# A change to a kernel

A Trainium2 kernel in raw Bass. Each change is traced through the code before it is run; then its result is given, and at the end why.

## The inputs

From the reference program:

~~~python
D_MODEL = 1024
BATCH = 1
SEQ = 512
DEPTH = 1
GRID_W = 64
CTX_LEN = 256
NA_HEADS = 8
NA_HEAD_DIM = 64
NA_WIDTH = NA_HEADS * NA_HEAD_DIM
NA_KH = 8
NA_KW = 16
NA_QB_W = 16
NA_KB_W = NA_QB_W + NA_KW
NA_NCB = GRID_W // NA_QB_W
HG_HEADS = 4
HG_DK = 128
HG_WIDTH = HG_HEADS * HG_DK
HG_CHUNK = 64
MIX_WIDTH = NA_WIDTH + HG_WIDTH
IN_COLS = 3 * NA_WIDTH + 5 * HG_WIDTH
PEER_HEADS = 8
PEER_NKEYS = 128
PEER_EXPERTS = PEER_NKEYS * PEER_NKEYS
PEER_TOPK = 16
PEER_DQ = 256
PEER_BLOCK = 128
N_MOD = 6
EPS = 1e-6
SB_HEADS = 8
SB_HEAD_DIM = 64
SB_WIDTH = SB_HEADS * SB_HEAD_DIM
MLA_HEADS = 8
MLA_NOPE_DIM = 64
MLA_ROPE_DIM = 32
MLA_V_DIM = 64
MLA_Q_RANK = 384
MLA_KV_RANK = 256
MLA_WIDTH = MLA_HEADS * MLA_V_DIM
MLA_QK_DIM = MLA_NOPE_DIM + MLA_ROPE_DIM
Q_BLOCK = 128
ROPE_BASE = 10000.0
SPLITS = (SB_WIDTH, SB_WIDTH, SB_WIDTH, SB_WIDTH,
          MLA_Q_RANK, MLA_KV_RANK, MLA_ROPE_DIM, MLA_WIDTH,
          D_MODEL, D_MODEL)
IN_WIDTH = int(sum(SPLITS))
def setup_inputs(seed=0):
    out = dict(first_inputs(seed))
    for name, value in second_inputs(seed + 1).items():
        if name != "x":
            out[name + "_2"] = value
    return out
def setup_inputs(seed=0):
    import zlib
    import numpy as np
    out = dict(_drawn_inputs(seed))
    spreads = {}
    factors = {'ctx': 2.833,
     'b_mod': 5.407,
     'norm1': 5.118,
     'norm2': 3.796,
     'na_rpb': 8.0,
     'hg_lb': 5.201,
     'hg_norm': 6.613,
     'b_ada_2': 8.0,
     'norm_gain_2': 8.0,
     'q_norm_gain_2': 8.0,
     'w_uq_2': 6.682,
     'kv_norm_gain_2': 8.0,
     'w_ukv_2': 3.224,
     'w_branch_b_2': 3.332,
     'final_norm_gain_2': 2.773}
    for name, (base, spread) in spreads.items():
        noise = np.random.default_rng([zlib.crc32(name.encode()), seed]).standard_normal(out[name].shape)
        drawn = base * np.exp(spread * noise) if base else spread * noise
        out[name] = jnp.asarray(drawn.astype(out[name].dtype))
    for name, factor in factors.items():
        out[name] = (out[name] * factor).astype(out[name].dtype)
    return out
~~~

## The kernel

This version passes the check below. Parts that the changes do not touch are left out, as marked.

~~~python
from contextlib import ExitStack
import numpy as np
import concourse.bass as bass
from concourse import mybir
F32 = mybir.dt.float32
F32R = mybir.dt.float32r
U32 = mybir.dt.uint32
BF16 = mybir.dt.bfloat16
I32 = mybir.dt.int32
ALU = mybir.AluOpType
ACT = mybir.ActivationFunctionType
AX = mybir.AxisListType
P = 128
D = 1024
T = 512
C = 256
KT = D // P
# ... lines 18 to 20 left out
HG = 4
EPS = 1e-6
# ... lines 23 to 25 left out
CHUNK = 512
SLOTS = 2
EXPERT_TILES = 2
# ... lines 29 to 40 left out
def col(k, name, a=0, b=None):
    start, count = COL[name]
    return k.cols[:, start + a:start + (count if b is None else b)]
# ... lines 44 to 49 left out
TOKEN_CHUNKS = ("in2", "in6")
PIECES1 = [(name, i) for name, n, _ in PIECE_ORDER for i in range(n)]
RAW1, PIECE1 = 3, KT * P
SQUARES_BEFORE, NORMS_BEFORE, TILES_BEFORE, PIECES_BEFORE = 3, 2, 2 * KT, len(PIECES1)
# ... lines 54 to 60 left out
    def __init__(self, first, last, tokens, kind, dest, N, tile=None):
        self.first, self.last, self.tokens, self.kind, self.dest, self.N = first, last, tokens, kind, dest, N
        self.tile = tile
def chain(eng, k):
    def link(ins):
        k.links += 1
        ins.then_inc(k.linked, 1)
        eng.wait_ge(k.linked, k.links)
    return link
def phase_project(k):
    nc, ps = k.nc, k.ps
    with ExitStack() as ctx:
        def sb(name, shape, dt=F32):
            return ctx.enter_context(nc.sbuf_tensor(name, shape, dt))
        highs, lows = sb("w1_high", [P, 2, PIECE1], F32R), sb("w1_low", [P, 2, PIECE1], F32R)
        h_high, h_low = sb("h1_high", [P, KT, T], F32R), sb("h1_low", [P, KT, T], F32R)
# ... lines 77 to 96 left out
        squares = [tiles(flat(k.kT)[:, 0:2048], T), tiles(flat(k.raws)[:, 0:2048], T), tiles(flat(k.kT)[:, 0:2048], C)]
# ... lines 98 to 216 left out
        def _(pool):
            pool.memset(k.ones[:], 1.0).then_inc(consts, 1)
# ... lines 219 to 223 left out
        def _(dve):
# ... lines 225 to 228 left out
            dve.tensor_tensor(lbt[:, 0, :], lb0, lbt[:, 2, :], ALU.subtract).then_inc(lbs, 1)
            dve.tensor_tensor(lbt[:, 1, :], lb1, lbt[:, 2, :], ALU.subtract).then_inc(lbs, 1)
            dve.wait_ge(sg_c, 1)
            dve.tensor_tensor(sc[:, :, 0], col(k, "c"), sgc[:, 0:8], ALU.mult).then_inc(silu_c, 1)
            dve.tensor_tensor(sc[:, :, 1], col(k, "c_ctx"), sgc[:, 8:16], ALU.mult).then_inc(silu_c, 1)
# ... lines 234 to 238 left out
            for h in range(2):
                dve.wait_ge(squared, h + 1)
                dve.tensor_reduce((rx, row_gate[:, 0:T])[h], squares[h].rearrange("p k t -> p t k"), AX.X, ALU.add).then_inc(gathered, 1)
            dve.wait_ge(squared, 3)
            dve.tensor_reduce(rc, squares[2].rearrange("p k t -> p t k"), AX.X, ALU.add).then_inc(gathered, 1)
            dve.wait_ge(summed, 1)
            dve.tensor_scalar(rx, ps[:, 5, :], 1.0 / D, EPS, ALU.mult, ALU.add).then_inc(root_in, 1)
# ... lines 246 to 250 left out
            dve.tensor_scalar(rc, ps[:, 6, 0:C], 1.0 / D, EPS, ALU.mult, ALU.add).then_inc(root_in, 1)
# ... lines 252 to 261 left out
            def h_lows(y, high, low, s, first):
                dve.wait_ge(scaled, first + KT)
                for t in range(KT):
                    dve.wait_ge(modulated, first + t + 1)
                    link(dve.tensor_scalar(y[:, t, :], y[:, t, :], a1[:, t, s:s + 1], m1[:, t, s:s + 1], ALU.mult, ALU.add))
                    dve.tensor_tensor(low[:, t, :], y[:, t, :], high[:, t, :].bitcast(F32), ALU.subtract).then_inc(lowered, 1)
# ... lines 268 to 336 left out
        def _(act):
# ... lines 338 to 341 left out
            def mod_copy(i):
                act.wait_ge(mod_mm, i + 1)
                act.activation(mod_rows[0:2, i * CHUNK:(i + 1) * CHUNK], ps[0:2, i, :], ACT.Copy).then_inc(mod_sb, 1)
            for h in range(2):
                act.wait_ge(load_x[h], 16)
                act.activation(squares[h], k.xT[:, 4 * h:4 * h + 4, :], ACT.Square).then_inc(squared, 1)
            act.wait_ge(load_c, 16)
            act.wait_ge(gathered, 1)
            act.activation(squares[2], ctxT, ACT.Square).then_inc(squared, 1)
# ... lines 351 to 353 left out
            act.activation(rx, rx, ACT.Sqrt).then_inc(root_out, 1)
            act.wait_ge(root_in, 2)
            act.activation(rc, rc, ACT.Sqrt).then_inc(root_out, 1)
            def high(p):
# ... lines 358 to 360 left out
                act.activation(highs[:, p % 2, :], raw_of(p), ACT.Copy).then_inc(raw_hi, 1)
# ... lines 362 to 375 left out
            for p in range(NP):
                if 2 < p + 2 < NP:
                    high(p + 2)
                for j in ends[p]:
# ... lines 380 to 393 left out
                    else:
                        act.activation(job.dest, src, ACT.Sigmoid if job.kind == "sigmoid" else ACT.Copy).then_inc(evac, 1)
        @block.tensor
        def _(pe):
# ... lines 398 to 415 left out
            pe.matmul(ps[:, 5, :], k.ones[:], row_gate[:, 0:T], start=False, stop=True).then_inc(summed, 1)
            mods(2)
            pe.wait_ge(gathered, 3)
            pe.matmul(ps[:, 6, 0:C], k.ones[:], rc, start=True, stop=True).then_inc(summed, 1)
# ... lines 420 to 424 left out
            def bank_free(j):
                if j >= NB:
                    pe.wait_ge(evac, j - NB + 1)
                    if jobs[j - NB].kind == "silu":
                        pe.wait_ge(gated, silu_before[j - NB])
            lowers = 0
            for p, (name, i) in enumerate(PIECES1):
                pe.wait_ge(raw_split, p + 1)
                wh, wl = highs[:, p % 2, :], lows[:, p % 2, :]
                for j in jobs_of[p]:
# ... lines 435 to 437 left out
                    h, l, base = (h_high, h_low, 0) if job.tokens == "x" else (hc_high, hc_low, KT)
                    steps = range(2 * i, 2 * i + 2) if name in TOKEN_CHUNKS else range(KT)
                    for t in steps:
# ... lines 441 to 443 left out
                        if name in TOKEN_CHUNKS:
                            cut, at_w = slice(job.tile * P, (job.tile + 1) * P), slice(t % 2 * CHUNK, (t % 2 + 1) * CHUNK)
                            last = split3(pe, ps[:, j % NB, :], (h[:, t, cut], l[:, t, cut]),
                                          (wh[:, at_w], wl[:, at_w]), t == 0, t == KT - 1)
                        else:
                            last = split3(pe, ps[:, j % NB, 0:job.N], (wh[:, t * P:(t + 1) * P], wl[:, t * P:(t + 1) * P]),
# ... lines 450 to 453 left out
                    last.then_inc(used, 1)
TABLE_AT = (16, 8, 0)
CTX_STEPS = 2
UNIT_STEPS = 11
def recurrent_steps():
# ... lines 459 to 466 stand in the diff
    WIN = ROWS * KB
    items = [(2 * hp + s, c) for hp in range(4) for c in range(NCB) for s in range(2)]
    N = len(items)
    variant = [0, 1, 1, 2]
    TILES = T // P
    LEV = 7
    HP = 2
    steps = recurrent_steps()
    SLOTS_N = N + 4
    fill = {n: [] for n in range(SLOTS_N)}
    for x, step in enumerate(steps):
        fill[min(x * (SLOTS_N - 1) // len(steps), SLOTS_N - 1)].append(step)
    with ExitStack() as ctx:
        def sb(name, shape, dt=F32, where=ctx):
            return where.enter_context(nc.sbuf_tensor(name, shape, dt))
# ... lines 482 to 485 left out
        state = sb("ctx_state", [P, 2, HG, P])
        suf = sb("suf", [P, HP, T])
        A = sb("A_diag", [P, HP * TILES, P])
        pred, toep, mask = k.pred, k.toep, k.mask
        first = k.raws[:].rearrange("p r c -> p (r c)")
        aoff = first[:, 0:12 * P].rearrange("p (h i t) -> p h i t", h=HP, i=6)
        pT = first[:, 12 * P:12 * P + 2 * T].rearrange("p (i t) -> p i t", i=2)
        kk, qd, kd = sb("kk", [P, HP, T]), sb("qd", [P, 2, HP, T]), sb("kd", [P, 2, HP, T])
# ... lines 494 to 497 left out
        turned, turned_sb, summed, stored = (k.sem("na_turned"), k.sem("na_turned_sb"), k.sem("na_pv"),
                                             k.sem("na_stored"))
        turned_c, turned_c_sb = k.sem("ctx_turned"), k.sem("ctx_turned_sb")
        state_mm, state_sb = k.sem("ctx_state_mm"), k.sem("ctx_state_sb")
        kk_ready, suf_one, q_ready, k_ready = k.sem("kk_ready"), k.sem("suf_one"), k.sem("q_ready"), k.sem("k_ready")
# ... lines 503 to 508 stand in the diff
            return 10 * unit + s
        def n_suf(unit, s):
            return 8 * unit + s
        def n_mm(unit, s, h=1):
            return 18 * unit + (2 * s + h + 1 if s <= LEV else s + 9)
        def n_cp(unit, s, h=1):
            return 16 * unit + 2 * s + h + 1
        def heads(unit):
            return slice(HP * (unit // 2), HP * (unit // 2) + HP)
# ... lines 518 to 520 left out
        def totals(pre, s, d):
# ... lines 522 to 524 left out
            return [x[:, :, at:at + 1].to_broadcast([P, HP * T // (2 * m), m]) for x in (a, b)]
# ... lines 526 to 565 left out
        def _(pe):
# ... lines 567 to 584 left out
            def values(i):
                h, c = items[i]
                pair = i // 2
                pe.wait_ge(turned_sb, i + 1)
                if i % 2 == 0 and pair:
                    pe.wait_ge(stored, pair)
# ... lines 591 to 610 left out
            def level(unit, s):
                d, H = unit % 2, HP * (unit // 2)
                if s == 0:
# ... lines 614 to 616 left out
                    elif unit % 2 == 0:
                        pe.wait_ge(rin, HP * (unit // 2))
# ... lines 619 to 650 left out
            def read_out(unit):
# ... lines 652 to 657 left out
                elif d == 0:
                    pe.wait_ge(hg_out, HP * (unit // 2))
# ... lines 660 to 674 left out
            def norms(pair):
                for h in range(HP):
                    pe.wait_ge(squares, HP * pair + h + 1)
                    pe.matmul(ps[:, 4 + h, :], k.ones[:], k.mixT[:, 4 + HP * pair + h, :], start=True,
                              stop=True).then_inc(norm_mm, 1)
            for n in range(SLOTS_N):
                if n < N:
                    scores(n)
                for kind, x, s in fill[n]:
                    if kind == "ctx":
                        context(x)
                    elif kind == "level":
# ... lines 687 to 693 stand in the diff
                if 0 <= n - 3 < N:
                    values(n - 3)
        @block.scalar
        def _(act):
            def copies(unit, s):
# ... lines 699 to 701 left out
                if s == 8:
                    if unit:
                        act.wait_ge(av, HP * unit)
                    act.activation(aoff[:, :, 0:2, :], ps[:, 4, :].rearrange("p (h i t) -> p h i t", i=2, t=P),
                                   ACT.Copy).then_inc(off_cp, 1)
                else:
                    act.activation(aoff[:, :, 2:6, :], ps[:, 4:6, :].rearrange("p h (i t) -> p h i t", t=P),
                                   ACT.Copy).then_inc(off_cp, 1)
            def squared(pair):
                for h in range(HP):
                    act.wait_ge(av, 2 * HP * pair + HP + h + 1)
                    act.activation(k.mixT[:, 4 + HP * pair + h, :], ps[:, 6 + h, :], ACT.Square).then_inc(squares, 1)
            def roots(pair):
                for h in range(HP):
                    act.wait_ge(rin, HP * pair + h + 1)
                    root = k.hq[:, HP * pair + h, :]
                    act.activation(root, root, ACT.Sqrt).then_inc(rooted, 1)
            for n in range(SLOTS_N):
# ... lines 720 to 742 left out
                if 0 <= n - 2 < N:
# ... lines 744 to 749 left out
                    act.activation(pT[:, i % 2, :], ps[:, 2, :], ACT.Copy).then_inc(turned_sb, 1)
                if 0 <= n - 3 < N and (n - 3) % 2:
                    pair = (n - 3) // 2
                    hp, c = divmod(pair, NCB)
                    act.wait_ge(summed, 2 * pair + 2)
                    act.activation(k.mixT[:, hp, :].rearrange("p (r c l) -> p c r l", r=ROWS, c=NCB)[:, c],
                                   ps[:, 3, 0:P].rearrange("p (r l) -> p r l", r=ROWS),
                                   ACT.Copy).then_inc(stored, 1)
        @block.vector
        def _(dve):
# ... lines 760 to 774 left out
            def inverse(i):
                dve.wait_ge(exped, i + 1)
                dve.reciprocal(sums[:, i, 1:2], sums[:, i, 0:1]).then_inc(recip, 1)
            def copied(unit, s):
                d = unit % 2
                for h in range(HP):
# ... lines 781 to 783 left out
                    if s == 0:
                        if unit and h == 0:
                            dve.wait_ge(av, HP * unit)
# ... lines 787 to 792 left out
            def q_free(unit, s):
# ... lines 794 to 798 left out
                elif s == 2:
                    dve.wait_ge(av, HP * unit)
                else:
                    dve.wait_ge(level_mm, n_mm(unit - 1, 9))
            def level(unit, s):
# ... lines 804 to 812 left out
                if 10 * unit + s - 1 < 2:
                    if unit == 0 and s == 1:
                        dve.wait_ge(state_mm, 2)
                    dve.tensor_tensor(q, k.hq[:, H, :], pre, ALU.mult).then_inc(q_ready, 1)
                else:
                    dve.tensor_tensor(halves(q, s, d)[1], halves(k.hq[:, H, :], s, d)[1], halves(pre, s, d)[1],
# ... lines 819 to 830 left out
            def read_out(unit):
                q_free(unit, 10)
                dve.tensor_tensor(qd[:, (10 * unit + 9) % 2], k.hq[:, heads(unit), :], k.fx[unit % 2][:, heads(unit), :],
                                  ALU.mult).then_inc(q_ready, 1)
            def norms(pair):
                for h in range(HP):
# ... lines 837 to 851 stand in the diff
                              toep[:, :, :, off:off + KB].rearrange("p a h m -> p (a h) m"),
                              mask[:, 0, :].unsqueeze(1).to_broadcast([P, ROWS * NH, KB]), ALU.add).then_inc(table, 1)
            for n in range(SLOTS_N):
                for kind, x, s in fill[n]:
                    if kind == "level":
                        level(x, s)
                    elif kind == "out":
                        read_out(x)
                if n < N:
                    item(n)
                if 0 <= n - 1 < N:
                    inverse(n - 1)
# ... lines 864 to 869 stand in the diff
GW2 = EXPERT_TILES * P
UH = 4
UNITS = (T // P) * 2 * PH // UH
DENSE = T - P
SELF = T // P - 1
BATCH = 8
BATCHES = DENSE // BATCH
PER_BLOCK = TOKEN_BLOCK // BATCH
# ... lines 878 to 883 stand in the diff
def unit_step(u):
    return OUT_G + 2 + 2 * u if u < 4 else OUT_G + 10 + 9 * (u - 4) // 4
def pick_step(n):
    if n < 44:
        return PICK_AT + (SPREAD_AT - PICK_AT) * n // 44
    if n < 106:
# ... lines 890 to 895 left out
def split3(pe, out, weights, moving, start, stop):
    (wh, wl), (mh, ml) = weights, moving
    pe.matmul(out, wh, mh, start=start, stop=False)
    pe.matmul(out, wh, ml, start=False, stop=False)
    return pe.matmul(out, wl, mh, start=False, stop=stop)
def phase_peer(k):
    nc, ps = k.nc, k.ps
    TT = T // P
    HH = 2 * PH
    UP = UH // 2
    GE = EXPERT_TILES
    TB = TOKEN_BLOCK
    OUT_T, WQ_T = GE * OUT_G, GE * WQ_G
    with ExitStack() as ctx:
        def sb(name, shape, dt=F32, where=ctx):
            return where.enter_context(nc.sbuf_tensor(name, shape, dt))
        h_high, h_low = sb("h_high", [P, KT, T], F32R), sb("h_low", [P, KT, T], F32R)
        u_raw = [k.u_first, sb("u_second", [P, KT * GW2])]
        u_high, u_low = sb("u_high", [P, 2, KT * GW2], F32R), sb("u_low", [P, 2, KT * GW2], F32R)
# ... lines 915 to 921 left out
        with ExitStack() as up:
            qp = sb("peer_q", [P, HH, T], where=up)
            sel = sb("peer_sel", [P, TT, 3, PH * TOPK], where=up)
            rest = up.enter_context(ExitStack())
            keys = sb("peer_keysT", [P, HH, NKEYS], where=rest)
            s_sb = sb("peer_s", [P, 3, UH, NKEYS], where=rest)
            s_cut = sb("peer_s_cut", [P, UH, NKEYS], where=rest)
            cand = sb("peer_cand", [P, UP, TOPK * TOPK], where=rest)
            pick = sb("peer_pick", [P, 2, UP * TOPK, TOPK], where=rest)
            top = sb("peer_top", [P, TT, PH, TOPK], where=rest)
            val = sb("peer_val", [P, UH, TOPK], where=rest)
            ind, indf = sb("peer_ind", [P, UH, TOPK], U32, where=rest), sb("peer_indf", [P, UH, TOPK], where=rest)
            pos, half = sb("peer_pos", [P, UP * TOPK], U32, where=rest), sb("peer_half", [P, 2, UP * TOPK], U32, where=rest)
            small, io16 = sb("peer_small", [P, 2, TT, PH], where=rest), sb("io16", [P, TOPK], I32, where=rest)
            rest.close()
            gs = sb("gates_sb", [P, 2, NKEYS, TB], where=up)
        with ExitStack() as spread:
            ones_of = sb("one_hots", [P, 2, 2, BATCH // 2, P, 2], BF16, where=spread)
            gated = sb("gated_one_hots", [P, 2, 3, BATCH // 2, P, 2], BF16, where=spread)
            gateT = sb("gateT", [P, 2, DENSE], where=spread)
            selT = sb("selT", [P, 5, DENSE], BF16, where=spread)
        v_raw = sb("v_raw", [P, 2, GE, D])
        v_high, v_low = sb("v_high", [P, 2, GE, D], F32R), sb("v_low", [P, 2, GE, D], F32R)
        w = sb("weighted", [P, 2, GE, DENSE])
        w_high, w_low = sb("w_high", [P, 2, GE, DENSE], F32R), sb("w_low", [P, 2, GE, DENSE], F32R)
# ... lines 947 to 952 stand in the diff
        resid = k.sem("c_resid")
        u_in, u_hi, u_split, u_mm, u_ev = k.u_in, k.w_highs, k.w_split, k.sem("u_mm"), k.sem("u_evac")
        h_hi, h_split, keys_in = k.h_highs, k.h_lows, k.sem("peer_keys_loaded")
        s_mm, s_ready, s_used = k.sem("peer_s_mm"), k.sem("peer_s_ready"), k.sem("peer_s_used")
        io_ready, shifted, exped, selected = k.sem("io_ready"), k.sem("top_shifted"), k.sem("top_exp"), k.sem("selected")
# ... lines 958 to 967 left out
        v = k.dram["peer_v"].rearrange("(g j p) d -> g p j d", p=P, j=GE)
        gates = k.gates.rearrange("p n (g j) t -> g p n (j t)", j=2 * GE)
# ... lines 970 to 991 left out
        def _(sp):
            def spill(g):
                for j in range(GE):
                    x = GE * g + j
                    sp.wait_ge(u_ev, x - OUT_T + 1)
                    sp.dma_start(gelu[g - OUT_G - WQ_G][:, j, :], gel[:, x % 4, :]).then_inc(spilled[x % 4], 16)
            written = 0
            for g in range(GROUPS):
                if g >= 2:
                    sp.wait_ge(u_split, PIECES_BEFORE + g - 1)
                if g:
                    sp.dma_start(u_raw[g % 2][:], raw_of(g)).then_inc(u_in[g % 2], 16)
# ... lines 1004 to 1025 left out
            sp.wait_ge(u_split, OUT_PIECES + WQ_G + U_G - 1)
# ... lines 1027 to 1030 left out
            sp.wait_ge(u_split, OUT_PIECES + WQ_G + U_G)
            gate_pair(1)
            spill(GROUPS - 1)
            for r in range(4):
                sp.wait_ge(spilled[r], 16 * ((PIECES_BEFORE + GE * U_G) // 4))
# ... lines 1036 to 1041 left out
        def _(pool):
# ... lines 1043 to 1045 left out
            pool.tensor_copy(iota[:], io_int[:].unsqueeze(2).to_broadcast([P, P, 2])).then_inc(io_ready, 1)
            def rows_by_index(n, table, total):
                if total >= PICKS and total % RING == 4 and total < PICKS + RING:
                    pool.wait_ge(row_used, PICKS)
                elif total >= RING:
                    pool.wait_ge(row_used, total - RING + 1)
# ... lines 1052 to 1057 stand in the diff
                    if x == 0:
                        pool.wait_ge(u_split, OUT_PIECES)
                    pool.tensor_tensor(u_low[:, x % 2], u_raw[x % 2][:], u_high[:, x % 2].bitcast(F32),
                                       ALU.subtract).then_inc(u_split, 1)
                for n in picks_at[x + OUT_G]:
                    if n == 0:
# ... lines 1064 to 1069 left out
        def _(pe):
            def bank_free(x):
                if 4 <= x < 4 + OUT_T:
                    pe.wait_ge(resid, x - 3)
                elif x >= 4 + OUT_T:
                    pe.wait_ge(u_ev, x - 4 - OUT_T + 1)
            def square_sum(t):
                pe.wait_ge(e_sq, SQUARES_BEFORE + t + 1)
                return pe.matmul(ps[:, 7, :], k.ones[:], squares[:, t, :], start=t == 0, stop=t == KT - 1)
            def scores(u):
# ... lines 1080 to 1085 left out
                for i in range(UH):
                    h = UH * c + i
                    last = pe.matmul(ps[:, 4 + u % 3, i * P:(i + 1) * P], qp[:, h, tt * P:(tt + 1) * P], keys[:, h, :],
                                     start=True, stop=True)
                last.then_inc(s_mm, 1)
            def spread(m):
                pe.wait_ge(built, m + 1)
                for x, bank in gate_banks(m):
                    if x >= 4:
                        pe.wait_ge(evac, x - 3)
                    for i in range(4):
                        pair, j = divmod(x % 2 * 4 + i, 2)
                        for part in range(3):
# ... lines 1099 to 1118 stand in the diff
                s = g - OUT_G
                if g == OUT_G + 1:
                    for t in range(KT):
                        cut = ps[:, 4 + t // 4, t % 4 * P:(t % 4 + 1) * P]
                        pe.matmul(cut, h_high[:, t, DENSE:T].bitcast(F32), k.ident[:], start=True, stop=False)
                        last = pe.matmul(cut, h_low[:, t, DENSE:T].bitcast(F32), k.ident[:], start=False, stop=True)
                    last.then_inc(h_turned, 1)
                if g == OUT_G + 2:
# ... lines 1127 to 1135 left out
                pe.wait_ge(u_split, OUT_PIECES + s + 1)
                for j in range(GE):
                    x = GE * g + j
# ... lines 1139 to 1141 left out
                    for t in range(KT):
                        if x == OUT_T:
                            pe.wait_ge(h_split, OUT_TILES + t + 1)
                        cut = slice(t * GW2 + j * P, t * GW2 + (j + 1) * P)
# ... lines 1146 to 1148 left out
                    last.then_inc(u_mm, 1)
            def down(g):
# ... lines 1151 to 1153 left out
                for n in range(KT):
                    if g == 0 and n < 4:
                        pe.wait_ge(u_ev, WQ_T + GE * U_G - 3 + n)
                    for j in range(GE):
                        cut = slice(n * P, (n + 1) * P)
# ... lines 1159 to 1170 left out
            for t in range(KT):
                pe.wait_ge(f_squared, 2 * t + 1)
                pe.matmul(ps[:, 0, :], k.ones[:], squares_1[:, t, :], start=t == 0, stop=t == KT - 1)
            pe.wait_ge(f_added, 1)
            pe.matmul(ps[:, 1, :], k.ones[:], squares_2[:, 0, :], start=True, stop=True)
        @block.scalar
        def _(act):
            def high(x):
                g = x + OUT_G
                act.wait_ge(u_in[g % 2], 16 * (g // 2 + 1))
                if g >= 2:
                    act.wait_ge(u_mm, GE * (g - 1))
                act.activation(u_high[:, x % 2], u_raw[x % 2][:], ACT.Copy).then_inc(u_hi, 1)
            def high_v(g):
                act.wait_ge(v_in[g % 2], 16 * (g // 2 + 1))
                if g >= 2:
                    act.wait_ge(v_mm, g - 1)
                act.activation(v_high[:, g % 2], v_raw[:, g % 2], ACT.Copy).then_inc(v_hi, 1)
# ... lines 1189 to 1198 stand in the diff
                if t in (1, 3, 5):
                    high((t + 3) // 2 - OUT_G)
            act.wait_ge(e_eps, NORMS_BEFORE + 1)
            act.activation(rt[:], rt[:], ACT.Sqrt).then_inc(e_root, 1)
            for t in range(KT):
                act.wait_ge(e_y, TILES_BEFORE + t + 1)
                act.activation(h_high[:, t, :], full[:, t, :], ACT.Identity, bias=k.mod[:, 24 + t:25 + t]).then_inc(h_hi, 1)
            high(1)
            for g in range(OUT_G, GROUPS):
                for u in units_at[g]:
# ... lines 1209 to 1211 left out
                    act.activation(s_sb[:, u % 3], ps[:, 4 + u % 3, :].rearrange("p (h n) -> p h n", n=NKEYS),
                                   ACT.Copy).then_inc(s_ready, 1)
                if g == OUT_G + 1:
                    act.wait_ge(h_turned, 1)
                    act.activation(h_tok[:], ps[:, 4:6, :].rearrange("p b t -> p (b t)"), ACT.Copy).then_inc(h_tokens, 1)
# ... lines 1217 to 1222 left out
                if g == TURN_AT:
                    for tt in range(SELF):
# ... lines 1225 to 1227 left out
                        act.activation(gateT[:, 0, tt * P:(tt + 1) * P], ps[:, 4 + tt, 2 * P:3 * P],
                                       ACT.Copy).then_inc(turned_sb, 1)
                for j in range(GE):
                    x = GE * g + j
                    for m in batches_at(g, j):
# ... lines 1233 to 1235 left out
                        for y, bank in gate_banks(m):
                            act.wait_ge(mixed, y + 1)
                            t0 = first * BATCH + y % 2 * 4
                            act.activation(gs[:, block_no % 2].rearrange("p a t -> p t a")[:, t0:t0 + 4, :],
                                           ps[:, bank, :].rearrange("p (t a) -> p t a", a=NKEYS), ACT.Copy).then_inc(evac, 1)
# ... lines 1241 to 1244 left out
                    act.wait_ge(u_mm, x + 1)
                    if x < OUT_T + WQ_T:
                        act.activation(qp[:, x - OUT_T, :], ps[:, x % 4, :], ACT.Copy).then_inc(u_ev, 1)
                    else:
                        n = x - OUT_T - WQ_T
                        if n >= 4:
                            act.wait_ge(spilled[x % 4], 16 * (PIECES_BEFORE // 4 + n // 4))
                        act.activation(gel[:, x % 4, :], ps[:, x % 4, 0:DENSE], ACT.Gelu).then_inc(u_ev, 1)
                if g + 2 < GROUPS:
                    high(g + 2 - OUT_G)
# ... lines 1255 to 1259 left out
            for t in range(KT):
                act.wait_ge(e_resid, t + 1)
                act.activation(squares_1[:, t, :], k.xT[:, t, :], ACT.Square).then_inc(f_squared, 1)
                if t == 0:
                    act.wait_ge(v_split, U_G)
                act.activation(squares_2[:, t, :], k.xT[:, t, :], ACT.Square,
                               scale=col(k, "norm_f", t, t + 1)).then_inc(f_squared, 1)
        @block.vector
        def _(dve):
            link = chain(dve, k)
            link(dve.scalar_tensor_tensor(a2[:], k.mod[:, 32:40], 1.0, col(k, "norm2"), ALU.add, ALU.mult))
            def low_out(g):
# ... lines 1272 to 1282 stand in the diff
                    dve.wait_ge(k.load_x[n // 4], 32)
# ... lines 1284 to 1289 stand in the diff
            dve.wait_ge(e_root, NORMS_BEFORE + 1)
            link(dve.reciprocal(rt[:], rt[:]))
            def h_lows(t):
                dve.wait_ge(h_hi, OUT_TILES + t + 1)
                dve.scalar_tensor_tensor(h_low[:, t, :], full[:, t, :], k.mod[:, 24 + t:25 + t],
                                         h_high[:, t, :].bitcast(F32), ALU.add, ALU.subtract).then_inc(h_split, 1)
            for t in range(KT):
                dve.scalar_tensor_tensor(full[:, t, :], k.xT[:, t, :], a2[:, t:t + 1], rt[:], ALU.mult, ALU.mult).then_inc(e_y, 1)
# ... lines 1298 to 1352 left out
            def shift(tts, n):
                g = sel[:, tts, 2, :].rearrange("p t (h c) -> p t h c", h=PH)
                size = [P, tts.stop - tts.start, PH, TOPK]
                dve.tensor_tensor(g, top[:, tts], top[:, tts, :, 0:1].to_broadcast(size), ALU.subtract).then_inc(shifted, 1)
# ... lines 1357 to 1374 left out
            def low_u(x):
                dve.wait_ge(u_hi, OUT_PIECES + x + 1)
                dve.wait_ge(u_split, OUT_PIECES + x)
                dve.tensor_tensor(u_low[:, x % 2], u_raw[x % 2][:], u_high[:, x % 2].bitcast(F32), ALU.subtract)\
                   .then_inc(u_split, 1)
# ... lines 1380 to 1409 left out
            def low_w(g):
                dve.wait_ge(w_hi, g + 1)
                dve.tensor_tensor(w_low[:, g % 2], w[:, g % 2], w_high[:, g % 2].bitcast(F32), ALU.subtract).then_inc(w_split, 1)
# ... lines 1413 to 1473 left out
        for kind, n in kinds:
# ... lines 1475 to 1540 left out
    elif name in ("kn", "kv"):
# ... lines 1542 to 1552 left out
def second_block(k):
    nc, ps = k.nc, k.ps
# ... lines 1555 to 1559 left out
    with ExitStack() as ctx:
        def sb(name, shape, dt=F32):
            return ctx.enter_context(nc.sbuf_tensor(name, shape, dt))
# ... lines 1563 to 1566 left out
        M = sb("mqkv", [P, 20, T])
        ghi, glo = sb("g2_high", [P, 5, T], F32R), sb("g2_low", [P, 5, T], F32R)
        w = sb("at_w", [P, AHEAD + 1, T])
        rest = sb("at_rest", [P, 2, T])
# ... lines 1571 to 1583 left out
        full, squares, rt = M[:, 0:8], M[:, 8:16], M[:, 16]
# ... lines 1585 to 1620 left out
        def _(sp):
# ... lines 1622 to 1628 left out
            for n in range(0, KT, 2):
                sp.wait_ge(o_done, n + 2)
                sp.dma_start(o[:, n:n + 2, :], full[:, n:n + 2, :]).then_inc(out_stored, 16)
# ... lines 1632 to 1648 left out
        def _(pe):
# ... lines 1650 to 1658 left out
            def tile(j):
# ... lines 1660 to 1662 left out
                if kind == "sv":
                    for tt in range(TT):
                        for t in range(2):
                            cut = slice(t * 512, (t + 1) * 512)
# ... lines 1667 to 1673 left out
                if kind == "kv":
                    rows = slice(n * P, (n + 1) * P)
                    for t in range(2):
                        cut = slice(t * 512, (t + 1) * 512)
# ... lines 1678 to 1764 left out
        def _(act):
            def high(i):
# ... lines 1767 to 1769 left out
                act.activation(whi[:, i % SPLITS, :], raw[:, i % RAWS, :], ACT.Copy).then_inc(w_high, 1)
            def evac(j):
# ... lines 1772 to 1782 left out
                if kind == "cq":
                    act.activation(cq[:, n, :], bank, ACT.Copy).then_inc(act_read, 1)
                elif kind == "ckv":
                    act.activation(ckv[:, n, :], bank, ACT.Copy).then_inc(act_read, 1)
                elif kind == "sq":
                    act.wait_ge(zeroed, 5)
                    act.activation(sq[0:DH, n, :], bank[0:DH], ACT.Copy, scale=DH ** -0.5)
                    act.activation(q_odd[n][DH:P], bank[DH:P], ACT.Copy, scale=DH ** -0.5).then_inc(act_read, 1)
                elif kind == "sk":
                    act.activation(sk[:, n, :], bank, ACT.Copy).then_inc(act_read, 1)
                elif kind == "uqm":
                    act.activation(mq[0:NOPE, n, :], bank[0:NOPE], ACT.Copy).then_inc(act_read, 1)
                elif kind == "kn":
                    act.activation(mk[0:NOPE, n, :], bank[0:NOPE], ACT.Copy).then_inc(act_read, 1)
                elif kind == "kv":
                    act.activation(mv[:, n, :], bank, ACT.Copy).then_inc(act_read, 1)
# ... lines 1799 to 1802 left out
                else:
# ... lines 1804 to 1808 left out
                    act.activation(ghi[:, n, :], (mo if kind == "mz" else so)[:, n, :], ACT.Copy).then_inc(t_high, 1)
            def exps(n):
# ... lines 1811 to 1815 left out
                if kind == "stick":
# ... lines 1817 to 1819 left out
                    act.activation(rest[:, n % 2, 0:W], ps[:, n % 2, 0:W], ACT.Sigmoid, scale=-1.0).then_inc(acted, 1)
# ... lines 1821 to 1823 left out
            def turned_out(n):
# ... lines 1825 to 1827 left out
                act.activation(pT[:, n % 2, 0:width(n)], ps[:, 2 + n % 2, 0:width(n)], ACT.Copy).then_inc(turned_sb, 1)
            act.wait_ge(n_eps, 1)
            act.activation(rt, rt, ACT.Sqrt).then_inc(n_root, 1)
            act.wait_ge(n_eps, 2)
            act.activation(rt1, rt1, ACT.Sqrt).then_inc(n_root, 1)
            high(0)
            for t in range(KT):
                act.wait_ge(n_y, t + 1)
                act.activation(hhi[:, t, :], full[:, t, :], ACT.Identity, bias=k.ada[:, t:t + 1]).then_inc(t_high, 1)
            for j in range(PROJECTED):
# ... lines 1838 to 1845 left out
                if (kind, n) == ("ckv", 1):
                    act.wait_ge(act_read, read_by(BY_ACT, j + 1))
                    for t in range(5):
                        act.activation(gsq[t], M[:, t, :], ACT.Square).then_inc(n_sq, 1)
                if (kind, n) == ("sq", 2):
                    for x, root in enumerate((rtq, rtkv)):
                        act.wait_ge(n_eps, x + 3)
                        act.activation(root, root, ACT.Sqrt).then_inc(n_root, 1)
                if kind == "sk":
                    for t in ((0, 1), (2,), (3,), (4,))[n]:
                        act.wait_ge(n_y, G0 + t + 1)
                        act.activation(ghi[:, t, :], M[:, t, :], ACT.Copy).then_inc(t_high, 1)
# ... lines 1858 to 1869 left out
            for j in range(ATTENDED, len(TILES2)):
# ... lines 1871 to 1874 left out
                if kind == "brb":
                    act.wait_ge(m_done, n + 1)
                    act.activation(hhi[:, n, :], merged[:, n, :], ACT.Copy).then_inc(t_high, 1)
                if kind == "wo":
                    act.wait_ge(dve_read, read_by(BY_DVE, j + 1))
                    act.activation(squares[:, n, :], k.xT[:, n, :], ACT.Square).then_inc(n_sq, 1)
            act.wait_ge(n_eps, 5)
            act.activation(rt, rt, ACT.Sqrt).then_inc(n_root, 1)
            for t in range(KT):
                act.wait_ge(n_y, O0 + t + 1)
                act.activation(full[:, t, :], full[:, t, :], ACT.Copy,
                               scale=col(k, "final_norm_gain_2", t, t + 1)).then_inc(o_done, 1)
        @block.vector
        def _(dve):
            link = chain(dve, k)
            def low(i):
                dve.wait_ge(w_high, i + 1)
                dve.tensor_tensor(wlo[:, i % SPLITS, :], raw[:, i % RAWS, :], whi[:, i % SPLITS, :].bitcast(F32),
                                  ALU.subtract).then_inc(w_low, 1)
            def evac(j):
# ... lines 1895 to 1908 left out
                elif kind in ("sz", "mz"):
# ... lines 1910 to 1916 left out
                    dve.tensor_tensor(glo[:, n, :], o, ghi[:, n, :].bitcast(F32), ALU.subtract).then_inc(t_low, 1)
# ... lines 1918 to 1987 left out
            dve.tensor_scalar(rt1, ps[:, 0, :], 1.0 / D, EPS, ALU.mult, ALU.add).then_inc(n_eps, 1)
            dve.wait_ge(n_root, 1)
            link(dve.reciprocal(rt, rt))
            for t in range(KT):
                dve.scalar_tensor_tensor(full[:, t, :], k.xT[:, t, :], a3[:, t:t + 1], rt, ALU.mult, ALU.mult).then_inc(n_y, 1)
                if t == 0:
                    low(0)
                else:
                    dve.wait_ge(t_high, t)
                    dve.scalar_tensor_tensor(hlo[:, t - 1, :], full[:, t - 1, :], k.ada[:, t - 1:t],
                                             hhi[:, t - 1, :].bitcast(F32), ALU.add, ALU.subtract).then_inc(t_low, 1)
            dve.wait_ge(t_high, KT)
            dve.scalar_tensor_tensor(hlo[:, KT - 1, :], full[:, KT - 1, :], k.ada[:, KT - 1:KT],
                                     hhi[:, KT - 1, :].bitcast(F32), ALU.add, ALU.subtract).then_inc(t_low, 1)
            for j in range(PROJECTED):
# ... lines 2003 to 2016 left out
                if (kind, n) == ("sq", 1):
                    dve.wait_ge(n_sum, 1)
                    for x, (root, bank, size) in enumerate(((rtq, 4, 3 * P), (rtkv, 5, 2 * P))):
                        dve.tensor_scalar(root, ps[:, bank, :], 1.0 / size, EPS, ALU.mult, ALU.add).then_inc(n_eps, 1)
# ... lines 2021 to 2029 left out
                if kind == "sv" and n < 3:
                    for t in ((0, 1), (2, 3), (4,))[n]:
                        dve.wait_ge(t_high, G0 + t + 1)
                        dve.tensor_tensor(glo[:, t, :], M[:, t, :], ghi[:, t, :].bitcast(F32), ALU.subtract).then_inc(t_low, 1)
# ... lines 2034 to 2054 left out
            dve.tensor_scalar(rt, ps[:, 5, :], 1.0 / D, EPS, ALU.mult, ALU.add).then_inc(n_eps, 1)
            dve.wait_ge(n_root, 5)
            link(dve.reciprocal(rt, rt))
            for t in range(KT):
                dve.tensor_tensor(full[:, t, :], k.xT[:, t, :], rt, ALU.mult).then_inc(n_y, 1)
def build(nc, dram, out):
    with ExitStack() as ctx:
        k = Kernel(nc=nc, dram=dram, out=out)
        def sem(name, n=None):
            if n is None:
                return ctx.enter_context(nc.semaphore(name))
            return [ctx.enter_context(nc.semaphore(f"{name}{i}")) for i in range(n)]
        def sb(name, shape, dt=F32, where=ctx):
            return where.enter_context(nc.sbuf_tensor(name, shape, dt))
        k.sem = sem
        k.linked, k.links = sem("dve_linked"), 0
        k.ps = ctx.enter_context(nc.psum_tensor("ps", [P, 8, 512], F32))
        k.xT = sb("xT", [P, KT, T])
        k.cols = sb("cols", [P, NCOL])
        k.ones = sb("ones", [P, P])
# ... lines 2075 to 2082 left out
        k.in_slot = sem("slot_transfer", 4)
        first = ctx.enter_context(ExitStack())
        k.mixT = sb("mixT", [P, KT, T], where=first)
        k.u_first = sb("u_first", [P, KT * EXPERT_TILES * P], where=first)
        k.u_in, k.preds, k.table_in = sem("u_loaded", 2), sem("pred_loaded"), sem("rpb_loaded")
        with ExitStack() as hg:
# ... lines 2089 to 2095 stand in the diff
                k.qT = sb("qT", [P, 4, T], where=na)
                k.kT = sb("kT", [P, 4, T + C], where=na)
                k.vw = sb("vw", [P, 8, 512], where=na)
                k.vc = sb("vc", [P, 2, 512], where=na)
                k.raws = sb("w1_raw", [P, RAW1, PIECE1], where=na)
# ... lines 2101 to 2106 stand in the diff
        k.gelu = nc.dram_tensor("gelu_up", [U_G, P, EXPERT_TILES, DENSE], F32, kind="Internal").ap()
        phase_peer(k)
        first.close()
        second_block(k)
def lay_out(inputs):
    f = {n: np.asarray(a) for n, a in inputs.items()}
# ... lines 2113 to 2122 left out
    a["win_mask"] = np.stack([np.where((key >= first) & (key < first + KB // 2), 0.0, NEG).astype(np.float32)
# ... lines 2124 to 2153 left out
~~~

## The check

Each version is built for the chip and then run in the instruction-level simulator with its race detector on. The run must end, and the outputs must be finite and agree with the reference within bounds. A version can fail by a data race, a semaphore race, a deadlock, NaN or inf, wrong values, a read of memory that it has not written, or a refusal by the build. The simulator fills memory that was never written with NaN and refuses most reads of bytes that still belong to an earlier tile.

## Change 1, to the kernel above

~~~diff
--- before.py
+++ after.py
@@ -459,8 +459,10 @@
     steps = [("ctx", d, 0) for d in range(2)]
     for unit in range(HG):
         steps += [("level", unit, s) for s in range(UNIT_STEPS - 1)] + [("out", unit, UNIT_STEPS - 1)]
-        if unit % 2:
-            steps.append(("norm", unit // 2, 0))
+        if unit == 1:
+            steps.append(("norm", 0, 0))
+    for h in range(2):
+        steps.insert(steps.index(("level", 2, 2 + 2 * h)) + 1, ("rest", 0, h))
     return steps
 def phase_mix(k):
     nc, ps = k.nc, k.ps
@@ -503,6 +505,7 @@
         suf_done, level_mm, level_cp, off_cp = k.sem("suf_updated"), k.sem("level_mm"), k.sem("level_copied"), k.sem("off_copied")
         av, squares, norm_mm = k.sem("av_done"), k.sem("hg_squares"), k.sem("hg_norm_mm")
         rooted, rin, hg_out = k.sem("hg_rooted"), k.sem("hg_root_in"), k.sem("hg_out")
+        k.head_norm = (squares, norm_mm, rin, rooted, hg_out)
         def n_k(unit, s):
             return 9 * unit + s
         def n_q(unit, s):
@@ -687,7 +690,7 @@
                         level(x, s)
                     elif kind == "out":
                         read_out(x)
-                    else:
+                    elif kind == "norm":
                         norms(x)
                 if 0 <= n - 2 < N:
                     turn(n - 2)
@@ -837,15 +840,15 @@
                     root = k.hq[:, HP * pair + h, :]
                     dve.wait_ge(norm_mm, HP * pair + h + 1)
                     dve.tensor_scalar(root, ps[:, 4 + h, :], 1.0 / P, EPS, ALU.mult, ALU.add).then_inc(rin, 1)
-                for h in range(HP):
-                    x = HP * pair + h
-                    root = k.hq[:, x, :]
-                    dve.wait_ge(rooted, x + 1)
-                    link(dve.reciprocal(root, root))
-                    dve.scalar_tensor_tensor(root, ps[:, 6 + h, :], col(k, "hg_norm", x, x + 1), root, ALU.mult,
-                                             ALU.mult).then_inc(hg_out, 1)
-                    dve.wait_ge(hg_out, x + 1)
-                    dve.tensor_tensor(k.mixT[:, 4 + x, :], root, k.hgate[:, x, :], ALU.mult)
+            def normed_head(pair, h):
+                x = HP * pair + h
+                root = k.hq[:, x, :]
+                dve.wait_ge(rooted, x + 1)
+                link(dve.reciprocal(root, root))
+                dve.scalar_tensor_tensor(root, ps[:, 6 + h, :], col(k, "hg_norm", x, x + 1), root, ALU.mult,
+                                         ALU.mult).then_inc(hg_out, 1)
+                dve.wait_ge(hg_out, x + 1)
+                dve.tensor_tensor(k.mixT[:, 4 + x, :], root, k.hgate[:, x, :], ALU.mult)
             dve.wait_ge(k.table_in, 32)
             off = TABLE_AT[0]
             dve.tensor_tensor(bias[:, 0].rearrange("p a h m -> p (a h) m"),
@@ -864,6 +867,8 @@
                 for kind, x, s in fill[n]:
                     if kind == "norm":
                         norms(x)
+                    elif kind == "rest":
+                        normed_head(x, s)
 OUT_G, WQ_G = 4, 8
 U_G = NKEYS // EXPERT_TILES
 GROUPS = OUT_G + WQ_G + U_G
@@ -878,6 +883,7 @@
 BLOCKS = DENSE // TOKEN_BLOCK
 PICKS = PH * TOPK
 RING = 5
+HGATE_AT = (137316 - 138244) // 4
 PICK_AT = 16
 TURN_AT = 43
 SPREAD_AT = 44
@@ -947,6 +953,10 @@
         squares_1, squares_2 = k.mixT, v_raw[:].rearrange("p a j (h t) -> p (a j h) t", t=T)
         cand_cut = s_cut[:].rearrange("p (h two) n -> p h (two n)", two=2)
         squares, full = qp[:, 0:KT], qp[:, KT:2 * KT]
+        flat_q = qp[:].rearrange("p n t -> p (n t)")
+        late_gate = [flat_q[:, HGATE_AT + (2 + h) * T:HGATE_AT + (3 + h) * T] for h in range(2)]
+        late_root = [full[:, h, :] for h in range(2)]
+        late_sq, late_sum, late_eps, late_rooted, late_out = k.head_norm
         quarters = k.mixT[:].rearrange("p (r two) t -> p r (two t)", two=2)
         gr = [x[:, 0:BLOCKS * 2 * GE * TB].rearrange("p (n j t) -> p n j t", n=BLOCKS, j=2 * GE) for x in u_raw]
         e_sq, e_sum, e_eps, e_root, e_y = k.squared, k.summed, k.root_in, k.root_out, k.scaled
@@ -1052,6 +1062,9 @@
                 pool.indirect_dma_start(out=row_of(total), out_offset=None, in_=table,
                                         in_offset=bass.IndirectOffsetOnAxis(ap=row_no[:, n:n + 1], axis=0))\
                     .then_inc(row_in[total % RING], 16)
+            pool.wait_ge(u_hi, PIECES_BEFORE + 2)
+            pool.wait_ge(u_split, PIECES_BEFORE + 1)
+            pool.tensor_tensor(u_low[:, 1], u_raw[1][:], u_high[:, 1].bitcast(F32), ALU.subtract).then_inc(u_split, 1)
             for x in range(WQ_G + U_G):
                 if x + OUT_G < SPREAD_AT:
                     pool.wait_ge(u_hi, OUT_PIECES + x + 1)
@@ -1099,20 +1112,29 @@
                             last = pe.matmul(ps[:, bank, i * P:(i + 1) * P], ones_of[:, m % 2, 1, pair, :, j],
                                              gated[:, m % 2, part, pair, :, j], start=part == 0, stop=part == 2)
                     last.then_inc(mixed, 1)
-            for g in range(OUT_G):
-                pe.wait_ge(u_split, PIECES_BEFORE + g + 1)
-                for j in range(GE):
-                    x = GE * g + j
-                    bank_free(x)
-                    for t in range(KT):
-                        if x == 0:
-                            pe.wait_ge(h_split, TILES_BEFORE + t + 1)
-                        cut = slice(t * GW2 + j * P, t * GW2 + (j + 1) * P)
-                        last = split3(pe, ps[:, x % 4, :], (u_high[:, g % 2, cut], u_low[:, g % 2, cut]),
-                                      (h_high[:, t, :], h_low[:, t, :]), t == 0, t == KT - 1)
-                    last.then_inc(u_mm, 1)
-                    if x >= 2:
-                        square_sum(x - 2)
+            for h in range(2):
+                pe.wait_ge(late_sq, 2 + h + 1)
+                pe.matmul(ps[:, 4 + h, :], k.ones[:], k.mixT[:, 6 + h, :], start=True, stop=True).then_inc(late_sum, 1)
+            def out_part(x, ts):
+                g, j = divmod(x, GE)
+                for t in ts:
+                    if x == 0:
+                        pe.wait_ge(h_split, TILES_BEFORE + t + 1)
+                    cut = slice(t * GW2 + j * P, t * GW2 + (j + 1) * P)
+                    last = split3(pe, ps[:, x % 4, :], (u_high[:, g % 2, cut], u_low[:, g % 2, cut]),
+                                  (h_high[:, t, :], h_low[:, t, :]), t == 0, t == KT - 1)
+                return last
+            for x in range(3):
+                pe.wait_ge(u_split, PIECES_BEFORE + x // GE + 1)
+                out_part(x, range(6))
+            for x in range(3):
+                out_part(x, range(6, KT)).then_inc(u_mm, 1)
+            square_sum(0)
+            for x in range(3, OUT_T):
+                pe.wait_ge(u_split, PIECES_BEFORE + x // GE + 1)
+                bank_free(x)
+                out_part(x, range(KT)).then_inc(u_mm, 1)
+                square_sum(x - 2)
             square_sum(KT - 2)
             square_sum(KT - 1).then_inc(e_sum, 1)
             for g in range(OUT_G, GROUPS):
@@ -1189,10 +1211,18 @@
             def high_w(g):
                 act.wait_ge(weighted, g + 1)
                 act.activation(w_high[:, g % 2], w[:, g % 2], ACT.Copy).then_inc(w_hi, 1)
+            for h in range(2):
+                act.activation(k.mixT[:, 6 + h, :], ps[:, 6 + h, :], ACT.Square).then_inc(late_sq, 1)
             high(-OUT_G)
-            for t in range(KT):
+            for t in range(6):
                 act.activation(h_high[:, t, :], k.mixT[:, t, :], ACT.Copy).then_inc(h_hi, 1)
+            for h in range(2):
+                act.wait_ge(late_eps, 2 + h + 1)
+                act.activation(late_root[h], late_root[h], ACT.Sqrt).then_inc(late_rooted, 1)
             high(1 - OUT_G)
+            for h in range(2):
+                act.wait_ge(late_out, 2 + 2 * h + 2)
+                act.activation(h_high[:, 6 + h, :], k.mixT[:, 6 + h, :], ACT.Copy).then_inc(h_hi, 1)
             for t in range(KT):
                 act.wait_ge(resid, t + 1)
                 act.activation(squares[:, t, :], k.xT[:, t, :], ACT.Square).then_inc(e_sq, 1)
@@ -1272,11 +1302,25 @@
                 dve.wait_ge(u_hi, PIECES_BEFORE + g + 1)
                 dve.tensor_tensor(u_low[:, g % 2], u_raw[g % 2][:], u_high[:, g % 2].bitcast(F32), ALU.subtract)\
                    .then_inc(u_split, 1)
-            low_out(0)
-            for t in range(KT):
+            def mix_low(t):
                 dve.wait_ge(h_hi, TILES_BEFORE + t + 1)
                 dve.tensor_tensor(h_low[:, t, :], k.mixT[:, t, :], h_high[:, t, :].bitcast(F32), ALU.subtract).then_inc(h_split, 1)
-            low_out(1)
+            for h in range(2):
+                dve.wait_ge(late_sum, 2 + h + 1)
+                dve.tensor_scalar(late_root[h], ps[:, 4 + h, :], 1.0 / P, EPS, ALU.mult, ALU.add).then_inc(late_eps, 1)
+            low_out(0)
+            for t in range(6):
+                mix_low(t)
+            for h in range(2):
+                root = late_root[h]
+                dve.wait_ge(late_rooted, 2 + h + 1)
+                link(dve.reciprocal(root, root))
+                dve.scalar_tensor_tensor(root, ps[:, 6 + h, :], col(k, "hg_norm", 2 + h, 3 + h), root, ALU.mult,
+                                         ALU.mult).then_inc(late_out, 1)
+                dve.wait_ge(late_out, 2 + 2 * h + 1)
+                dve.tensor_tensor(k.mixT[:, 6 + h, :], root, late_gate[h], ALU.mult).then_inc(late_out, 1)
+            mix_low(6)
+            mix_low(7)
             for n in range(KT):
                 dve.wait_ge(u_mm, n + 1)
                 if n % 4 == 0:
@@ -1284,6 +1328,7 @@
                 dve.scalar_tensor_tensor(k.xT[:, n, :], ps[:, n % 4, :], k.mod[:, 16 + n:17 + n], k.xT[:, n, :],
                                          ALU.mult, ALU.add).then_inc(resid, 1)
                 if n in (1, 3):
+                    dve.wait_ge(u_split, PIECES_BEFORE + (n + 3) // 2)
                     low_out((n + 3) // 2)
             dve.wait_ge(e_sum, NORMS_BEFORE + 1)
             dve.tensor_scalar(rt[:], ps[:, 7, :], 1.0 / D, EPS, ALU.mult, ALU.add).then_inc(e_eps, 1)
@@ -2089,7 +2134,6 @@
             k.hq = sb("hq", [P, HG, T], where=hg)
             k.fx = [sb(f"fx{d}", [P, HG, T], where=hg) for d in range(2)]
             k.fc = [k.u_first[:, d * HG * C:(d + 1) * HG * C].rearrange("p (h t) -> p h t", h=HG) for d in range(2)]
-            k.hgate = sb("hgate", [P, HG, T], where=hg)
             k.ix = sb("ix", [P, 4, 512], where=hg)
             k.ic = sb("ic", [P, 2, 512], where=hg)
             with ExitStack() as na:
@@ -2101,6 +2145,7 @@
                 k.toep = k.raws[:].rearrange("p r c -> p (r c)").rearrange("p (a h m) -> p a h m", a=ROWS, h=NH)
                 k.mask = sb("win_mask", [P, 3, KB], where=na)
                 k.pred = sb("pred", [P, 2, 7, P], mybir.dt.uint8, where=na)
+                k.hgate = sb("hgate", [P, HG, T], where=na)
                 phase_project(k)
                 phase_mix(k)
         k.gates = nc.dram_tensor("gates", [NKEYS, BLOCKS, NKEYS, TOKEN_BLOCK], F32, kind="Internal").ap()
~~~

### Trace

1. The hunks, in the diff's order.
- `recurrent_steps`: only `("norm", 0, 0)` stays; `("rest", 0, h)` is inserted after `("level", 2, 2)` and `("level", 2, 4)`.
- `k.head_norm` exports `squares, norm_mm, rin, rooted, hg_out`.
- TensorE in `phase_mix`: `else` becomes `elif kind == "norm"`.
- VectorE: the second half of `norms` becomes `normed_head(pair, h)`, using `k.hq`, banks 6+h, `k.mixT`, `k.hgate`.
- VectorE loop: `"rest"` calls `normed_head`.
- New constant `HGATE_AT`.
- `late_gate` (slices of `qp`), `late_root` (`full[:, h]`), and the five semaphores renamed `late_*`.
- GpSimd takes over the `u_low[:, 1]` subtraction and increments `u_split`.
- TensorE in `phase_peer`: two sums into banks 4 and 5; the output projection is split at t = 6 for x = 0..2.
- ScalarE: squares of banks 6 and 7 into `mixT[:, 6+h]`, Sqrt of `late_root`, late `h_high` copies.
- VectorE: the late normalisation, `mix_low`, `low_out(1)` removed.
- VectorE: a new `u_split` wait before `low_out(2)` and `low_out(3)`.
- `k.hgate` leaves the `hg` scope and is allocated last in the `na` scope.

2. The value of `HGATE_AT`. 137316 − 138244 = −928, and −928 // 4 = −232 elements. `flat_q` has HH·T = 16·512 = 8192 columns. For h = 0 the slice is −232 + 1024 = 792 to 1304; for h = 1 it is 1304 to 1816. Both are positive and inside the tensor, so indexing does not fail. The columns fall in `qp[:, 1]` to `qp[:, 3]`, which is the `squares` half (`squares, full = qp[:, 0:KT], qp[:, KT:2 * KT]`).

3. Who writes `qp[:, 792:1816]` under the name `peer_q` before `dve.tensor_tensor(k.mixT[:, 6 + h, :], root, late_gate[h], ALU.mult)`? The printed writers of `qp` include these:
- `late_root[h]`, which is `full[:, h]`, columns 4096 to 5120, outside the range.
- `act.activation(squares[:, t, :], k.xT[:, t, :], ACT.Square)`, behind `act.wait_ge(resid, t + 1)`. `resid` comes from the VectorE loop over n, which stands after the `late_gate` read in the same program and needs `u_mm`, which itself depends on `mix_low(7)`.
- `act.activation(qp[:, x - OUT_T, :], ...)`, later still.

No printed line writes those columns first. The gate values were written in `phase_project` under the name `k.hgate`, a tensor of the `na` scope that closes before `phase_peer(k)` allocates `peer_q`. The constant is a difference of two addresses, so the read counts on the old bytes of `hgate` lying under `qp`. Those bytes still belong to an earlier tile, and the simulator refuses such a read. If the offset does not match the allocation, the bytes belong to another freed tensor or were never written, which is the same kind of fault. It is met at h = 0 on every schedule that reaches that line. Lines 915–921 and 970–991 are left out; nothing in the diff adds a copy of `hgate`.

4. Can something stop the run earlier, in `phase_mix`? The `"rest"` step on TensorE is now skipped by the `elif`. On VectorE `normed_head(0, 0)` waits `rooted >= 1` and `normed_head(0, 1)` waits `rooted >= 2`. ScalarE's `roots(0)` supplies both after `rin` 1 and 2 from `norms(0)`, which precedes them. The ScalarE dispatch over `fill[n]` is in the omitted lines 720–742, so its handling of the new kind cannot be traced.

5. Banks 6 and 7 of pair 0 are now read later, during unit 2. TensorE's `read_out(2)` has `pe.wait_ge(hg_out, HP * (unit // 2))`, that is `hg_out >= 2`. Both increments come from `normed_head`, placed after levels 2 and 4 of unit 2 and so before `("out", 2, 10)`. The wait can be met and orders the overwrite. `root` is `k.hq[:, 0]` or `k.hq[:, 1]`, while unit 2 uses `heads(2) = slice(2, 4)`, so these do not overlap. TensorE's `pe.wait_ge(rin, 2)` at unit 2, s = 0 frees banks 4 and 5 and still follows `norms(0)`.

6. Counts on entering `phase_peer`. With pair 1 removed, `squares`, `norm_mm`, `rin`, `rooted` and `hg_out` each stand at 2, provided the omitted ScalarE dispatch calls `squared` and `roots` only for pair 0. The late waits are then:
- `late_sq` 3, 4: met by the two Square activations.
- `late_sum` 3, 4: met by the matmuls into banks 4 and 5.
- `late_eps` 3, 4 and `late_rooted` 3, 4: one increment per h each.
- `late_out`: VectorE raises it to 3 and waits 3, then 4; for h = 1 it raises 5, waits 5, then 6. ScalarE waits 4 and 6.

All increments of each semaphore come from one engine in program order. The waits that went with the removed `squared(1)` (`av`) are replaced by nothing printed, so the first Square reads of banks 6 and 7 rely on the boundary between the two phases, whose lines are omitted.

7. The overwrite of `mixT[:, 6+h]`. ScalarE writes the squares, TensorE reads them behind `late_sq`, and VectorE overwrites them after `late_sum`, `late_eps` and `late_rooted`. ScalarE copies to `h_high[:, 6+h]` behind `late_out`, and `mix_low(6)` waits `h_hi >= TILES_BEFORE + 7`. That chain is ordered. Banks 6 and 7 are read by ScalarE first and by VectorE only after `late_rooted`, so the two never meet in a bank. `square_sum(0)` writes bank 7 after `out_part(0, ...)` has waited `h_split` for t = 7, which follows the VectorE read of bank 7.

8. For the output projection's pieces `u_split` now has two writers. Write B for `PIECES_BEFORE`. VectorE's `low_out(0)` gives B+1. GpSimd waits `u_hi >= B+2` and `u_split >= B+1`, then gives B+2. At n = 1 VectorE waits B+2 and gives B+3; at n = 3 it waits B+3 and gives B+4. Each value has one possible source. GpSimd's operands are all SBUF, which is legal. `u_low[:, 1]` is read by TensorE at x = 2 behind `u_split >= B+2`.

9. A cycle in the reordered projection? TensorE's x = 0..2 for t < 6 needs `h_split` from `mix_low(0..5)`, which needs ScalarE's six copies, none blocked. `high(1 - OUT_G)` follows the two Sqrts, whose `late_eps` VectorE issues first. TensorE blocked at x = 2 on B+2 is released by GpSimd independently of VectorE. Banks 0, 1 and 2 each hold one open group, with `start` only at t = 0. x = 4 reuses bank 0 behind `resid >= 1`. `low_out(2)` rewrites slot 0 after `u_mm >= 2`, the last use of group 0. No cycle appears.

10. Space. `hgate` keeps its 8 KiB per partition and only changes place; `phase_peer` allocates nothing new.

11. Weighing. The semaphore counts and bank orders of steps 4 to 9 close on printed lines, with some dispatch lines unseen. The fault of step 3 does not depend on the schedule: `late_gate[0]` is read from `peer_q` at columns that nothing has written under that name, and that hold a freed tensor's bytes. The forecast is a refused read at the first late gate multiplication.

Verdict before the run: it reads memory that it has not written, or goes out of bounds (chance of passing: 12 in 100).

### Result

The version read memory that it had not written, or went out of bounds.

~~~text
RuntimeError: Attempt to read data for sbuf tensor peer_q (id: 66) accessed memory that's potentially conflicting with
  - hgate (line 2113, 
~~~

## Why change 1 failed

Another version passed the same check. Against the failing version:

~~~diff
--- before.py
+++ after.py
@@ -883,7 +883,6 @@
 BLOCKS = DENSE // TOKEN_BLOCK
 PICKS = PH * TOPK
 RING = 5
-HGATE_AT = (137316 - 138244) // 4
 PICK_AT = 16
 TURN_AT = 43
 SPREAD_AT = 44
@@ -953,8 +952,7 @@
         squares_1, squares_2 = k.mixT, v_raw[:].rearrange("p a j (h t) -> p (a j h) t", t=T)
         cand_cut = s_cut[:].rearrange("p (h two) n -> p h (two n)", two=2)
         squares, full = qp[:, 0:KT], qp[:, KT:2 * KT]
-        flat_q = qp[:].rearrange("p n t -> p (n t)")
-        late_gate = [flat_q[:, HGATE_AT + (2 + h) * T:HGATE_AT + (3 + h) * T] for h in range(2)]
+        late_gate = [k.hgate[:, 2 + h, :] for h in range(2)]
         late_root = [full[:, h, :] for h in range(2)]
         late_sq, late_sum, late_eps, late_rooted, late_out = k.head_norm
         quarters = k.mixT[:].rearrange("p (r two) t -> p r (two t)", two=2)
~~~

The message names both tensors: a read of `peer_q` over bytes still belonging to `hgate`. The gate values were written under `k.hgate`. The change reads them through `flat_q`, a view of `qp`: `HGATE_AT` is −928 // 4 = −232, so `late_gate` covers columns 792 to 1304 and 1304 to 1816 (taking `HH` as 16, from `qp[:, KT:2 * KT]`), inside `squares`. The printed writes there wait on `resid` or `u_mm`, both later than `dve.tensor_tensor(k.mixT[:, 6 + h, :], root, late_gate[h], ALU.mult)`, likely the refused read.

The deciding rule is the simulator's, and the message reports it: most reads of bytes last written under an earlier tensor, this one included, are refused under a later one.

The repair drops `HGATE_AT` and `flat_q` and sets `late_gate = [k.hgate[:, 2 + h, :] ...]`, so reader and writer share one name. This removes the hand-computed offset, but `hgate`'s `na` scope is still closed and `peer_q` still overlaps it. The passing run shows that the values survive until that read; if the overlap lies under `squares`, the printed writes there come later.

On a chip (not run) the old read is harmless only if `peer_q` starts 928 bytes after `hgate`. The message confirms an overlap, not that offset.

The trace in hindsight. One clause of step 9 is false: GpSimd does not release TensorE at x = 2 independently of VectorE. It waits `pool.wait_ge(u_split, PIECES_BEFORE + 1)`, which VectorE's `low_out(0)` supplies, and a `u_hi` count that ScalarE reaches only after the `late_eps` increments from VectorE. Both stand earlier in VectorE's program than anything that needs x = 2, so step 9's conclusion of no cycle still holds. Step 3 decided the forecast: it listed printed writers of `qp` and found that no printed line writes columns 792 to 1816 before the gate multiplication. The message settles its open question: the bytes do belong to `hgate`.

Step 2 took `HH` as 16 without a printed `PH`. Steps 4 and 6 rested on the omitted ScalarE dispatch, step 6 also on the phase boundary, and step 3 on omitted lines holding no copy of `hgate`. The passing version keeps all those lines, so in the simulator the counts of steps 6 and 8 hold and no cycle arises; that settles nothing about the chip. The trace named no second fault.

To carry over. When a read moves into a later phase and reaches its data through a view of a newly allocated tensor at a hand-computed address difference, list who writes those columns under the new tensor's name before the read; with no such writer the simulator refuses most such reads.
